# A change to a kernel

A Trainium2 kernel in raw Bass. Each change is traced through the code before it is run; then its result is given, and at the end why.

## The inputs

From the reference program:

~~~python
D_MODEL = 1024
BATCH = 1
SEQ = 1024
DEPTH = 1
HEAD_DIM = 64
ATTN_GROUPS = ((128, 1), (512, 4), (2048, 16))
HEADS_PER_GROUP = 4
N_ATTN_HEADS = HEADS_PER_GROUP * len(ATTN_GROUPS)
ATTN_WIDTH = N_ATTN_HEADS * HEAD_DIM
ATTN_OUT_WIDTH = HEADS_PER_GROUP * HEAD_DIM
LRU_WIDTH = D_MODEL
LRU_BLOCKS = 16
LRU_BLOCK_WIDTH = LRU_WIDTH // LRU_BLOCKS
LRU_C = 8.0
CONV_WIDTH = 4
N_EXPERTS = 16
CAPACITY_FACTOR = 2
EXPERT_FF = 2 * D_MODEL
ROPE_THETA = 10000.0
NORM_EPS = 1e-6
NEG_INF = -1e30
IN_WIDTH = 3 * ATTN_WIDTH + 2 * LRU_WIDTH + 2 * D_MODEL
IN_SPLITS = (ATTN_WIDTH, 2 * ATTN_WIDTH, 3 * ATTN_WIDTH, 3 * ATTN_WIDTH + LRU_WIDTH,
             3 * ATTN_WIDTH + 2 * LRU_WIDTH, 3 * ATTN_WIDTH + 2 * LRU_WIDTH + D_MODEL)
kernel_name = 'hybrid_dilated_attn_rglru_ec_moe_block'
~~~

The reference program's inputs, by name, type and shape:

~~~text
x: float32 [1, 1024, 1024]
c: float32 [1, 1024]
positions: int32 [1, 1024]
w_ada: float32 [1, 1024, 6144]
b_ada: float32 [1, 6144]
norm1_w: float32 [1, 1024]
w_in: float32 [1, 1024, 6400]
q_norm_w: float32 [1, 12, 64]
k_norm_w: float32 [1, 12, 64]
conv_w: float32 [1, 4, 1, 1024]
conv_b: float32 [1, 1024]
lru_w_a: float32 [1, 2, 16, 64, 64]
lru_b_a: float32 [1, 2, 1024]
lru_w_x: float32 [1, 2, 16, 64, 64]
lru_b_x: float32 [1, 2, 1024]
lru_lambda: float32 [1, 2, 1024]
w_attn_branch: float32 [1, 256, 1024]
w_lru_branch: float32 [1, 1024, 1024]
w_out: float32 [1, 1024, 1024]
norm2_w: float32 [1, 1024]
w_router: float32 [1, 1024, 16]
w_gate: float32 [1, 16, 1024, 2048]
w_up: float32 [1, 16, 1024, 2048]
w_down: float32 [1, 16, 2048, 1024]
~~~

## The kernel

This version passes the check below. Parts that the changes do not touch are left out, as marked.

~~~python
from contextlib import ExitStack
import numpy as np
import concourse.bass as bass
from concourse import mybir
P = 128
F32 = mybir.dt.float32
F32R = mybir.dt.float32r
I32 = mybir.dt.int32
U32 = mybir.dt.uint32
ALU = mybir.AluOpType
ACT = mybir.ActivationFunctionType
AX = mybir.AxisListType
D = 1024
T = 1024
KC = D // P
TT = T // P
HALF = 512
HD = 64
GROUPS = 3
ROWS = 32
SLOTS = 4
AW = GROUPS * SLOTS * HD
# ... lines 23 to 25 left out
CAP = 2 * T // E
EPS = 1e-6
NEG = -1e30
UNIT = 256
RAW = 3
IN_Q, IN_K, IN_V = 0, AW, 2 * AW
# ... lines 32 to 36 left out
KEYS = G0_KEYS + 2 * G12_KEYS
M0_PAD = P + 3
CONV = 4
C_ID = 0
C_ONE = C_ID + P
C_EPS = C_ONE + 1
C_SEL = C_EPS + 1
# ... lines 44 to 54 left out
def constants():
# ... lines 56 to 58 left out
    c[:, C_ONE] = 1.0
    c[:, C_SEL + ROWS - 2:C_SEL + ROWS] = (p[:, None] // HD == np.arange(2)[None, :]) / HD
    half = HD // 2
    c[:, C_SIGN] = np.where(p % HD < half, -1.0, 1.0)
# ... lines 63 to 71 left out
    c[:, C_PI2] = np.pi / 2
    return c
def fetch_plan():
    plan = [("ada", u, "dve") for u in range(8)]
    ada = lambda u: ("ada", u, "dve")
# ... lines 77 to 83 stand in the diff
        plan += [("ga", n, "dve"), ("gl", n, "dve"), ("attn", n, "pe")]
    plan += [("out", n, "dve") for n in range(4)]
    return plan
class Build:
    def __init__(self, nc, ctx, dram):
# ... lines 89 to 104 stand in the diff
        self.hi_ready = self.sem("hi_ready")
        self.split_ready = self.sem("split_ready")
        self.pair_done = self.sem("pair_done")
        self.out_hi = self.sem("out_hi")
        self.out_read = self.sem("out_read")
        self.issued = 0
    def rings(self, ctx, place):
        self.raw = place.rearrange("p (s n) -> p s n", s=RAW)
        self.hi = self.sb("hi_ring", [P, 2, D], F32R, ctx)
        self.lo = self.sb("lo_ring", [P, 2, D], F32R, ctx)
    def sb(self, name, shape, dt=F32, ctx=None):
        return (ctx or self.ctx).enter_context(self.nc.sbuf_tensor(name, shape, dt))
# ... lines 117 to 120 left out
    def source(self, kind, n):
        d = self.dram
        w_in = d["w_in"][0].rearrange("(c p) n -> p c n", p=P)
        rows = lambda w: w.rearrange("(c p) n -> p c n", p=P)
        cols = lambda w, start: w[:, :, start:start + UNIT]
        if kind == "ada":
            return cols(rows(d["w_ada"][0]), n * UNIT)
        if kind == "qk":
# ... lines 129 to 134 stand in the diff
        if kind == "lru":
            return rows(d["w_lru_branch"][0])[:, 4 * (n % 2):4 * (n % 2) + 4, n // 4 * HALF:(n // 4 + 1) * HALF]
        if kind == "attn":
            return cols(rows(d["w_attn_branch"][0]), n * UNIT)
        return rows(d["w_out"][0])[:, 2 * n:2 * n + 2, :]
    def unit(self, kind, n):
# ... lines 141 to 147 stand in the diff
    def fetch_until(self, sp, kind, n):
        self.fetch_count(sp, min(self.order[(kind, n)] + RAW + 1, len(self.plan)))
    def fetch_count(self, sp, total):
        while self.issued < total:
            u = self.issued
            k, m, _ = self.plan[u]
            if u >= RAW:
                group, count = self.freed_by[u - RAW]
                if group == "ada":
                    sp.wait_ge(self.ada_read, count)
# ... lines 158 to 164 stand in the diff
                for i, src in enumerate(self.source(k, m)):
                    sp.dma_start(self.item(k, m, i), src).then_inc(self.raw_in[u % RAW], 16)
            else:
                sp.dma_start(self.unit(k, m), self.source(k, m)).then_inc(self.raw_in[u % RAW], 16)
            self.issued += 1
    def arrived(self, eng, kind, n):
        u = self.order[(kind, n)]
        fetches = sum(2 if k == "xy" else 1 for k, _, _ in self.plan[u % RAW:u + 1:RAW])
        eng.wait_ge(self.raw_in[u % RAW], 16 * fetches)
    def item(self, kind, n, i):
        raw = self.unit(kind, n)
        if kind == "xy":
            s = self.order[(kind, n)] % RAW
# ... lines 178 to 184 stand in the diff
        return raw[:, :, i * P:(i + 1) * P]
# ... lines 186 to 198 stand in the diff
        self.nc.scalar.activation(self.shaped(self.hi, kind, k % 2), self.item(kind, n, i),
# ... lines 200 to 205 stand in the diff
                                     ALU.subtract).then_inc(self.split_ready, 1)
    def project(self, out2, kind, n, i, moving_hi, moving_lo):
        k = self.items[(kind, n)] + i
        self.nc.tensor.wait_ge(self.split_ready, k + 1)
        whi, wlo = (self.shaped(r, kind, k % 2) for r in (self.hi, self.lo))
        for half in range(2):
            cols = slice(half * HALF, (half + 1) * HALF)
# ... lines 213 to 217 left out
        last.then_inc(self.pair_done, 1)
# ... lines 219 to 226 left out
def out_high(b, act, g, n):
    b.arrived(act, "out", n)
    b.nc.scalar.activation(g.h_hi[:, 2 * n:2 * n + 2, :], b.unit("out", n), ACT.Copy).then_inc(b.out_hi, 1)
def out_low(b, dve, g, n):
    dve.wait_ge(b.out_hi, n + 1)
    b.nc.vector.tensor_tensor(g.h_lo[:, 2 * n:2 * n + 2, :], b.unit("out", n),
                              g.h_hi[:, 2 * n:2 * n + 2, :].bitcast(F32), ALU.subtract).then_inc(b.out_read, 1)
def ada_unit(b, dve, chain, u, acc, acc_free, cact):
    b.arrived(dve, "ada", u)
    if u >= 2:
        dve.wait_ge(acc_free, u - 1)
    w = b.unit("ada", u)
    a = acc[:, u % 2, :]
    chain(b.nc.vector.tensor_scalar(a, w[:, 0, :], cact[:, 0:1], None, ALU.mult))
    for c in range(1, KC):
        ins = b.nc.vector.scalar_tensor_tensor(out=a, in0=w[:, c, :], scalar=cact[:, c:c + 1], in1=a,
                                               op0=ALU.mult, op1=ALU.add)
        if c < KC - 1:
            chain(ins)
    ins.then_inc(b.ada_read, 1)
def ada_sum(b, pe, u, acc, acc_free, ps_mod, ones_col):
    pe.wait_ge(b.ada_read, u + 1)
    for i in range(2):
        last = b.nc.tensor.matmul(ps_mod[:, 2 * u + i:2 * u + i + 1], acc[:, u % 2, i * P:(i + 1) * P],
                                  ones_col, start=True, stop=True)
    last.then_inc(acc_free, 1)
def stage_norm(b, g):
    nc, d = b.nc, b.dram
    with ExitStack() as ctx:
# ... lines 256 to 260 left out
        xt_ps, h_hi, h_lo = b.sem("xt_ps"), b.sem("h_hi"), b.sem("h_lo")
# ... lines 262 to 272 left out
        ps_mod = b.ps("ps_mod0", [P, HALF], ctx)
        ps_x = b.ps("ps_x", [P, 4, HALF], ctx)
        const, par_a, par_b, mod, cact, acc = g.const, g.par_a, g.par_b, g.mod, g.cact, g.acc
# ... lines 276 to 278 left out
        def _(sp):
            sp.dma_start(const[:, 0:C_SEL], d["const"][:, 0:C_SEL]).then_inc(const_in, 16)
# ... lines 281 to 285 left out
            sp.dma_start(const[:, C_SEL:], d["const"][:, C_SEL:]).then_inc(rest_in, 16)
            b.fetch_until(sp, "ada", 7)
        @block.scalar
        def _(act):
# ... lines 290 to 300 left out
            nc.scalar.activation(cact[:, :], ps_par[:, 2 * P:2 * P + KC], ACT.Silu).then_inc(silu_ready, 1)
            for tile, at, ap in parts:
                n = ap.shape[0] // P
                act.dma_start(tile[at:at + n, :], rows(ap)).then_inc(rows_in, 16)
# ... lines 305 to 312 left out
            nc.scalar.activation(std[:, :], ss[:, :], ACT.Sqrt, scale=1.0 / D,
                                 bias=const[:, C_EPS:C_EPS + 1]).then_inc(std_ready, 1)
# ... lines 315 to 320 left out
            for j in range(0, 2 * KC, 2):
                c = j // 2
                act.wait_ge(xt_ps, j + 2)
                if j >= 4:
                    act.wait_ge(h_lo, j - 2)
# ... lines 326 to 328 left out
                nc.scalar.activation(g.h_hi[:, c, 0:HALF], h32[:, j % 4, :], ACT.Copy).then_inc(h_hi, 1)
                act.wait_ge(h32_act, c + 1)
                nc.scalar.activation(g.h_hi[:, c, HALF:T], h32[:, (j + 1) % 4, :], ACT.Copy).then_inc(h_hi, 1)
        def low(dve, j):
            c, cols = j // 2, slice(j % 2 * HALF, (j % 2 + 1) * HALF)
            dve.wait_ge(h_hi, j + 1)
            nc.vector.tensor_tensor(g.h_lo[:, c, cols], h32[:, j % 4, :], g.h_hi[:, c, cols].bitcast(F32),
                                    ALU.subtract).then_inc(h_lo, 1)
        @block.vector
        def _(dve):
            chain = Chain(dve, link)
            dve.wait_ge(silu_ready, 1)
            for u in range(8):
                ada_unit(b, dve, chain, u, acc, g.acc_free, cact)
# ... lines 343 to 348 left out
            for i in range(2):
                b.split_low(dve, "qk", 0, i)
            dve.wait_ge(rest_in, 16)
            dve.wait_ge(par_ready, 2)
            dve.wait_ge(g.acc_free, 8)
            chain(nc.vector.tensor_tensor(mod[:, 0:16], ps_mod[:, 0:16], par_a[:, A_BADA:A_BADA + 16], ALU.add))
            nc.vector.scalar_tensor_tensor(out=mod[:, 8:16], in0=mod[:, 8:16], scalar=1.0, in1=par_a[:, A_N1:A_N1 + 8],
                                           op0=ALU.add, op1=ALU.mult).then_inc(mod_ready, 1)
            dve.wait_ge(mod_ready, 1)
            def modulate(c):
                j = 2 * c
                dve.wait_ge(xt_ps, j + 1)
                if j >= 4:
                    dve.wait_ge(h_lo, j - 3)
                nc.vector.tensor_scalar(h32[:, j % 4, :], ps_x[:, j % 4, :], mod[:, 8 + c:9 + c],
                                        mod[:, c:c + 1], ALU.mult, ALU.add).then_inc(h32_dve, 1)
# ... lines 365 to 372 left out
        def _(pe):
            pe.wait_ge(const_in, 16)
            pe.wait_ge(c_in, 16)
            nc.tensor.transpose(ps_par[:, 2 * P:2 * P + KC], rows_a[A_C:A_C + KC, :],
                                const[0:KC, C_ID:C_ID + KC]).then_inc(c_ps, 1)
            for u in range(6):
                ada_sum(b, pe, u, acc, g.acc_free, ps_mod, const[:, C_ONE:C_ONE + 1])
            pe.wait_ge(rows_in, 16 * 10)
            pe.wait_ge(silu_ready, 1)
            nc.tensor.transpose(ps_par[:, 0:A_END], rows_a[:, :], const[0:A_END, C_ID:C_ID + A_END])
            nc.tensor.transpose(ps_par[:, P:P + B_END], rows_b[:, :],
                                const[0:B_END, C_ID:C_ID + B_END]).then_inc(par_ps, 1)
            for u in (6, 7):
                ada_sum(b, pe, u, acc, g.acc_free, ps_mod, const[:, C_ONE:C_ONE + 1])
            for j in range(2 * KC):
# ... lines 388 to 390 left out
                for i in range(4):
                    t = 4 * half + i
                    pe.wait_ge(xn_ready, TT)
                    last = nc.tensor.transpose(ps_x[:, j % 4, i * P:(i + 1) * P], x[:, t, c * P:(c + 1) * P],
                                               const[:, C_ID:C_ID + P])
                last.then_inc(xt_ps, 1)
def stage_qkv(b, g):
# ... lines 398 to 404 stand in the diff
        rot_read, rotated = b.sem("rot_read"), b.sem("qk_rotated")
        std_ready, inverted, rstd_hi, rstd_lo = b.sem("qk_std"), b.sem("qk_rstd"), b.sem("rstd_hi"), b.sem("rstd_lo")
        spread_ps, normalised = b.sem("spread_ps"), b.sem("qk_normalised")
        v_ps, v_read, link, mod_ready = b.sem("v_ps"), b.sem("v_read"), b.sem("qkv_link"), b.sem("mod_ready")
        rot = b.sb("rotated", [P, T], ctx=ctx)
# ... lines 410 to 416 stand in the diff
        pos = g.attn_t[:, 0, :].bitcast(I32)
        ps_a = b.ps("ps_proj", [P, 4, HALF], ctx)
        ps_s = b.ps("ps_headsums", [P, 2, HALF], ctx)
        ps_r = b.ps("ps_spread", [P, HALF], ctx)
        ps_mod = b.ps("ps_mod1", [P, HALF], ctx)
        const, par_a, mod, cact, acc = g.const, g.par_a, g.mod, g.cact, g.acc
# ... lines 423 to 428 stand in the diff
        block = ctx.enter_context(nc.Block())
# ... lines 430 to 436 stand in the diff
            for at in (0, ROWS):
                nc.scalar.activation(head_rows[at:at + ROWS, :, :],
                                     const[at:at + ROWS, C_ID + at:C_ID + at + n_heads].unsqueeze(2).to_broadcast(
                                         [ROWS, n_heads, HD]), ACT.Copy).then_inc(rstd_hi, 1)
            act.wait_ge(folded, 1)
            nc.scalar.activation(sin[:, :], angle[:, :], ACT.Sin, scale=const[:, C_SIGN:C_SIGN + 1]).then_inc(trig, 1)
            nc.scalar.activation(cos[:, :], angle[:, :], ACT.Abs).then_inc(trig, 1)
            act.wait_ge(trig, 2)
            nc.scalar.activation(cos[:, :], cos[:, :], ACT.Sin, scale=-1.0,
                                 bias=const[:, C_PI2:C_PI2 + 1]).then_inc(trig, 1)
            for j in range(n_qk):
                act.wait_ge(b.pair_done, item(j) + 1)
# ... lines 449 to 456 left out
                if j + 2 < n_qk:
                    b.split_high(act, "qk", (j + 2) // 2, j % 2)
                else:
                    b.split_high(act, "v", 0, j % 2)
# ... lines 461 to 463 left out
                for n in range(4):
                    dst, src = slice(32 * n, 32 * n + 32), slice(32 * (n ^ 1), 32 * (n ^ 1) + 32)
                    act.dma_start(swapped[dst, :], raw_qk[src, j % 2, :]).then_inc(swap_in, 16)
            act.wait_ge(rotated, n_qk)
            act.wait_ge(sum_done, n_qk)
# ... lines 469 to 483 stand in the diff
            two_pi = 2 * np.pi
            c1 = 6.28125
            c2 = float(np.round((two_pi - c1) * 2 ** 21) / 2 ** 21)
            c3 = two_pi - c1 - c2
            magic = 1.5 * 2 ** 23
            dve.wait_ge(pos_in, 16)
            chain(nc.vector.tensor_copy(angle[:, :], pos[:, :]))
            chain(nc.vector.tensor_scalar(angle[:, :], angle[:, :], const[:, C_FREQ:C_FREQ + 1], None, ALU.mult))
            chain(nc.vector.tensor_scalar(turns[:, :], angle[:, :], 1 / two_pi, magic, ALU.mult, ALU.add))
            chain(nc.vector.tensor_scalar(turns[:, :], turns[:, :], magic, None, ALU.subtract))
            for part in (c1, c2, c3):
                chain(nc.vector.scalar_tensor_tensor(out=angle[:, :], in0=turns[:, :], scalar=-part,
                                                     in1=angle[:, :], op0=ALU.mult, op1=ALU.add))
# ... lines 497 to 500 left out
            def rotate(j):
# ... lines 502 to 505 left out
                nc.vector.tensor_tensor(rot[:, :], swapped[:, :], sin[:, :], ALU.mult).then_inc(rot_read, 1)
                chain(nc.vector.tensor_tensor(raw, raw, cos[:, :], ALU.mult))
                dve.wait_ge(rot_read, j + 1)
                nc.vector.tensor_tensor(place(j), rot[:, :], raw, ALU.add).then_inc(rotated, 1)
            for j in range(n_qk):
                if j >= 1:
                    rotate(j - 1)
                ada_unit(b, dve, chain, 8 + j, acc, g.acc_free, cact)
                if j + 2 < n_qk:
                    b.split_low(dve, "qk", (j + 2) // 2, j % 2)
                else:
                    b.split_low(dve, "v", 0, j % 2)
            rotate(n_qk - 1)
            dve.wait_ge(std_ready, 1)
            nc.vector.reciprocal(rstd[:, :], rstd[:, :]).then_inc(inverted, 1)
# ... lines 521 to 540 stand in the diff
            nc.vector.scalar_tensor_tensor(out=mod[:, 32:40], in0=mod[:, 32:40], scalar=1.0,
                                           in1=par_a[:, A_N2:A_N2 + 8], op0=ALU.add,
                                           op1=ALU.mult).then_inc(mod_ready, 1)
        @block.tensor
        def _(pe):
            def head_sums(j):
                pe.wait_ge(sq_ready, 2 * j + 1)
                at = C_SEL + ROWS - 2 - 2 * j
                for h in range(2):
                    last = nc.tensor.matmul(ps_s[0:ROWS, h, :], const[:, at:at + ROWS], square[:, halves[h]],
                                            start=(j == 0), stop=(j == n_qk - 1))
                last.then_inc(sum_done, 1)
            b.project(proj_out(0), "qk", 0, 0, g.h_hi, g.h_lo)
            for j in range(n_qk):
                if j + 1 < n_qk:
                    if j:
                        pe.wait_ge(sq_ready, 2 * j)
                    b.project(proj_out(j + 1), "qk", (j + 1) // 2, (j + 1) % 2, g.h_hi, g.h_lo)
                head_sums(j)
                ada_sum(b, pe, 8 + j, acc, g.acc_free, ps_mod, const[:, C_ONE:C_ONE + 1])
            def spread_one(m):
                j, h = divmod(m, 2)
                if m == 0:
                    pe.wait_ge(rstd_lo, 1)
                if m >= 3:
# ... lines 566 to 599 stand in the diff
    n_units = len(units)
    with ExitStack() as ctx:
        s_ps, s_read, max_ready, p_ready = b.sem("s_ps"), b.sem("s_read"), b.sem("max_ready"), b.sem("p_ready")
        t_ps, t_read_act, t_read_dve = b.sem("t_ps"), b.sem("t_read_act"), b.sem("t_read_dve")
        pv_done, o_read, link = b.sem("pv_done"), b.sem("o_read"), b.sem("attn_link")
        prob = b.sb("prob", [P, 2, KEYS], ctx=ctx)
        prob_t = b.sb("prob_t", [P, KEYS], ctx=ctx)
        stat = b.sb("stat", [P, 4, 6], ctx=ctx)
        attn = g.acc
        ps_s = b.ps("ps_s", [P, 3, HALF], ctx)
        ps_t = b.ps("ps_t", [P, 3, HALF], ctx)
        ps_o = b.ps("ps_o", [P, 2, HALF], ctx)
        const = g.const
        flat_s = ps_s[:, :, :].rearrange("p a n -> p (a n)")
        flat_t = ps_t[:, :, :].rearrange("p a n -> p (a n)")
        ident = const[:, C_ID:C_ID + P]
# ... lines 616 to 618 left out
        def heads(first, group, s):
            base = HD * (s % 2)
            return g.qk(first + 2 * group + s // 2)[base:base + HD, :]
        @block.tensor
        def _(pe):
            def scores(u):
# ... lines 625 to 627 left out
                for group in range(GROUPS):
                    q = classes(heads(0, group, s))[:, c, i * P:(i + 1) * P]
                    k = heads(QK_CHUNKS, group, s)
                    if group == 0:
                        at = 384 * i
                        parts = [(0, k[:, at:at + HALF]), (HALF, k[:, at + HALF:at + G0_KEYS])]
                    else:
                        parts = [((G0_KEYS, 2 * HALF)[group - 1], classes(k)[:, c, :])]
# ... lines 636 to 652 left out
                                               attn[:, tile % 2, ch * P:(ch + 1) * P], ident)
                return last
            def values(u):
                c, i, s = units[u]
                pe.wait_ge(t_read_act, u + 1)
# ... lines 658 to 667 stand in the diff
                if step < n_units:
                    scores(step)
                if 1 <= step <= n_units:
                    transpose(step - 1)
                if step >= 2:
# ... lines 673 to 676 left out
        def _(act):
            def evacuate(u):
# ... lines 679 to 681 left out
                nc.scalar.activation(prob_t[:, 0:HALF], ps_t[:, 0, :], ACT.Copy).then_inc(t_read_act, 1)
            for i in range(2):
                b.split_high(act, "xy", 0, i)
# ... lines 685 to 692 left out
        def _(dve):
            chain = Chain(dve, link)
            def maximum(u):
# ... lines 696 to 703 left out
                for n, (dst, src, width, mask) in enumerate(parts):
                    ins = nc.vector.tensor_tensor_reduce(
                        out=prob[:, u % 2, dst:dst + width], in0=flat_s[:, src:src + width],
                        in1=const[:, mask:mask + width], scale=HD ** -0.5,
                        scalar=st[:, n - 1:n] if n else -3e38, op0=ALU.add, op1=ALU.max,
                        accum_out=st[:, n:n + 1])
                    if n < 2:
                        chain(ins)
                ins.then_inc(s_read, 1)
                dve.wait_ge(s_read, u + 1)
                nc.vector.tensor_scalar(st[:, 3:4], st[:, 2:3], -1.0, None, ALU.mult).then_inc(max_ready, 1)
            def attn_evacuate(tile):
                c, i = divmod(tile, 2)
                out = g.attn_t[:, :, :].rearrange("p a (j r) -> p a r j", r=4)[:, :, c, i * P:(i + 1) * P]
                return nc.vector.tensor_copy(out, ps_t[:, 2, P:3 * P].rearrange("p (a n) -> p a n", a=2))
            def evacuate(u):
# ... lines 720 to 724 left out
                nc.vector.tensor_copy(prob_t[:, HALF:KEYS], flat_t[:, HALF:KEYS]).then_inc(t_read_dve, 1)
            def normalise(u):
                tile, s = divmod(u, SLOTS)
                st = stat[:, u % 4, :]
                dve.wait_ge(pv_done, u + 1)
                chain(nc.vector.reciprocal(st[:, 5:6], st[:, 4:5]))
                nc.vector.tensor_scalar(attn[:, tile % 2, s * HD:(s + 1) * HD], ps_o[:, u % 2, 0:HD],
                                        st[:, 5:6], None, ALU.mult).then_inc(o_read, 1)
# ... lines 733 to 743 left out
def stage_lru(b, g):
    nc, d = b.nc, b.dram
    with ExitStack() as ctx:
# ... lines 747 to 782 left out
        def _(act):
            link = Chain(act, link_act)
            def gate_weights(j):
# ... lines 786 to 788 left out
                nc.scalar.activation(wg_hi[:, :, :], wg[:, :, :], ACT.Copy).then_inc(sem["wg_hi"], 1)
            def conv_high(j):
# ... lines 791 to 793 left out
                nc.scalar.activation(xc_hi[:, :], xc[:, j % 2, :], ACT.Copy).then_inc(sem["xc_hi"], 1)
            def gelu(j):
                act.wait_ge(b.pair_done, item(j, 1) + 1)
# ... lines 797 to 841 left out
        def _(dve):
            link = Chain(dve, link_dve)
            def conv(j):
                dve.wait_ge(b.pair_done, item(j, 0) + 1)
# ... lines 846 to 864 left out
            def before_root(j, way, a2, z, tanh, ix):
                dve.wait_ge(sem[a2], j + 1)
                nc.vector.scalar_tensor_tensor(out=root[:, way, :], in0=recur[:, way, :], scalar=1.0,
                                               in1=root[:, way, :], op0=ALU.add, op1=ALU.mult).then_inc(sem[z], 1)
                dve.wait_ge(sem[tanh], 2 * j + 2)
                nc.vector.scalar_tensor_tensor(out=inp[:, way, :], in0=inp[:, way, :], scalar=1.0,
                                               in1=xc[:, j % 2, :], op0=ALU.add, op1=ALU.mult).then_inc(sem[ix], 1)
            def after_root(j, way, root_done, ix, u):
                dve.wait_ge(sem[root_done], j + 1)
                dve.wait_ge(sem[ix], j + 1)
                nc.vector.scalar_tensor_tensor(out=inp[:, way, :], in0=inp[:, way, :], scalar=0.5,
                                               in1=root[:, way, :], op0=ALU.mult, op1=ALU.mult).then_inc(sem[u], 1)
# ... lines 877 to 892 left out
            nc.vector.tensor_scalar(half_bias[:, :], par[:, B_BA:B_BA + 32], 0.5, None,
                                    ALU.mult).then_inc(sem["decay"], 1)
# ... lines 895 to 903 left out
            for j in range(KC):
# ... lines 905 to 923 left out
                nc.vector.tensor_tensor(g.lru_t[:, j, :], g.lru_t[:, j, :], h, ALU.mult).then_inc(sem["lru_done"], 1)
# ... lines 925 to 952 left out
def stage_merge(b, g):
    nc = b.nc
    with ExitStack() as ctx:
# ... lines 956 to 963 left out
        ps_a = lambda i: ps_b[:, 2 * i:2 * i + 2, :]
# ... lines 965 to 974 left out
        def piece_free(eng, k):
            if k >= 2 and k % 2 == 0:
                eng.wait_ge(piece_done, k // 2)
            elif k >= 2:
                eng.wait_ge(b.pair_done, lru_item(k - 2) + 1)
        def leave(eng, step, banks, copy):
            o, h = steps[step]
            for n in banks:
                if n < 3:
                    eng.wait_ge(step_ps, 3 * step + n + 1)
                else:
                    eng.wait_ge(b.pair_done, lru_item(KC * step + KC - 1) + 1)
# ... lines 987 to 991 left out
        def _(act):
            copy = lambda dst, src: nc.scalar.activation(dst, src, ACT.Copy).then_inc(left_act, 1)
            for k in range(n_pieces):
# ... lines 995 to 997 left out
                nc.scalar.activation(piece_hi[:, k % 2, :], piece(k), ACT.Copy).then_inc(piece_hi_ready, 1)
# ... lines 999 to 1003 left out
            for n in range(pairs):
                for q in range(4):
                    act.wait_ge(b.pair_done, item(n, q) + 1)
# ... lines 1007 to 1016 left out
        def _(dve):
# ... lines 1018 to 1031 left out
            for n in range(pairs):
# ... lines 1033 to 1040 left out
                for i in range(2):
                    c = 2 * n + i
                    dve.wait_ge(gate_tanh, 4 * n + 3 + i)
                    nc.vector.scalar_tensor_tensor(out=gate(2 + i), in0=gate(2 + i), scalar=1.0, in1=g.merged[:, c, :],
                                                   op0=ALU.add, op1=ALU.mult).then_inc(lru_gated, 1)
                    dve.wait_ge(branch_ps, c + 1)
                    nc.vector.scalar_tensor_tensor(out=gate(i), in0=gate(i), scalar=1.0, in1=flat(ps_a(i)),
                                                   op0=ALU.add, op1=ALU.mult).then_inc(attn_read, 1)
# ... lines 1049 to 1052 left out
        def _(pe):
            for k in range(n_pieces):
                step, c = divmod(k, KC)
                if k % 2 == 0:
                    pe.wait_ge(b.split_ready, lru_item(k) + 1)
# ... lines 1058 to 1068 left out
                last.then_inc(piece_done if k % 2 == 0 else b.pair_done, 1)
            for n in range(pairs):
# ... lines 1071 to 1090 left out
                pe.sem_inc(b.raw_pe, 1)
def stage_out(b, g, out, h2_dram):
    nc, d = b.nc, b.dram
    with ExitStack() as ctx:
# ... lines 1095 to 1101 left out
        spare = g.lru_t
# ... lines 1103 to 1111 left out
        const, mod = g.const, g.mod
# ... lines 1113 to 1149 left out
        def _(act):
# ... lines 1151 to 1155 left out
            def m_high(t):
                if t >= 2:
                    act.wait_ge(sem["mix_ps"], t - 1)
                nc.scalar.activation(m_hi[:, t % 2, :, :], g.merged[:, :, t * P:(t + 1) * P],
                                     ACT.Copy).then_inc(sem["m_hi"], 1)
# ... lines 1161 to 1167 left out
            for t in range(TT):
# ... lines 1169 to 1175 left out
                nc.scalar.activation(stat[:, t % 2, 1:2], stat[:, t % 2, 0:1], ACT.Sqrt, scale=1.0 / D,
                                     bias=const[:, C_EPS:C_EPS + 1]).then_inc(sem["std"], 1)
# ... lines 1178 to 1182 left out
                nc.scalar.activation(h2_t[:, :, :].rearrange("p c n -> p (c n)"), flat_tr,
                                     ACT.Copy).then_inc(sem["tr_read"], 1)
# ... lines 1185 to 1188 left out
            nc.scalar.activation(aff, flat_tr[0:2 * E, 0:HALF], ACT.Copy).then_inc(sem["aff_ready"], 1)
            act.wait_ge(sem["mix_ps"], TT)
            for n in range(SPLIT_AHEAD):
                act.wait_ge(g.tile_in[n], 16)
                for i in range(2):
                    nc.scalar.activation(half(tile_hi[:, n, :], i), half(raw_tile(g, n), i), ACT.Copy).then_inc(g.hi_ready, 1)
# ... lines 1195 to 1203 left out
        def _(dve):
            chain = Chain(dve, link)
# ... lines 1206 to 1239 left out
            nc.vector.tensor_tensor(by_tile, by_tile, soft[:, 2, :].unsqueeze(2).to_broadcast([P, TT, E]),
                                    ALU.mult).then_inc(sem["affinity"], 1)
# ... lines 1242 to 1319 left out
TILES = [("gate", 0), ("up", 0), ("gate", 1), ("up", 1), ("gate", 2), ("up", 2), ("down", 0),
         ("gate", 3), ("up", 3), ("down", 1), ("down", 2), ("down", 3)]
NT = len(TILES)
QUARTER = FF // 4
TILE = KC * QUARTER
RAW_TILES = 6
# ... lines 1326 to 1328 left out
TURNS = {2: 0, 4: 1, 7: 2, 8: "x", 9: 3}
# ... lines 1330 to 1337 left out
def fetch_tile(d, g, sp, e, t, lo_ready=None, split=None):
    kind, q = TILES[t]
# ... lines 1340 to 1345 left out
    if split is not None:
        sp.wait_ge(lo_ready, 2 * split)
    sp.dma_start(dst, src).then_inc(g.tile_in[t % RAW_TILES], 16)
def stage_experts(b, g, out, h2_dram):
    nc, d = b.nc, b.dram
    with ExitStack() as ctx:
# ... lines 1352 to 1357 left out
        h_hi, h_lo = b.sb("moe_h_hi", [P, 4, 4, P], F32R, ctx), b.sb("moe_h_lo", [P, 4, 4, P], F32R, ctx)
# ... lines 1359 to 1374 left out
        at = {name: t for t, name in enumerate(TILES)}
# ... lines 1376 to 1382 left out
        def _(sp):
# ... lines 1384 to 1386 left out
            def expert(e, last=False):
                for t in range(FETCHED_AHEAD, NT if last else NT + FETCHED_AHEAD):
                    split = e * NT + t - RAW_TILES + 1
# ... lines 1390 to 1394 left out
        def _(act):
            def high(e, t):
# ... lines 1397 to 1399 left out
                for i in range(2):
                    nc.scalar.activation(half(w_hi[:, t % 2, :], i), half(raw_tile(g, t), i), ACT.Copy).then_inc(hi_ready, 1)
            def turn(count, what):
                src, hi, _ = turn_view(what)
                act.wait_ge(turned, count)
                nc.scalar.activation(hi, src, ACT.Copy).then_inc(turn_hi, 1)
            act.wait_ge(gate2_ps, 1)
            nc.scalar.activation(gate2[:, :], flat_down, ACT.Copy).then_inc(gate2_ready, 1)
            turn(1, "x")
            def expert(e, last=False):
                for t, (kind, q) in enumerate(TILES):
                    if not last or t + SPLIT_AHEAD < NT:
                        high(e, t + SPLIT_AHEAD)
                    if t in TURNS and not (last and TURNS[t] == "x"):
                        count = turns_before(e, TURNS[t]) + 1
# ... lines 1415 to 1422 left out
        def _(dve):
# ... lines 1424 to 1428 left out
            def turn(count, what):
                src, hi, lo = turn_view(what)
                dve.wait_ge(turn_hi, count)
                nc.vector.tensor_tensor(lo, src, hi.bitcast(F32), ALU.subtract).then_inc(turn_lo, 1)
            turn(1, "x")
            def expert(e, last=False):
                for t, (kind, q) in enumerate(TILES):
                    if kind == "up":
                        dve.wait_ge(tile_done, e * NT + t + 1)
                        dve.wait_ge(silu_ready, e * 4 + q + 1)
                        nc.vector.tensor_tensor(hidden[:, :], hidden[:, :], up_bank(q), ALU.mult).then_inc(hidden_ready, 1)
                    if not last or t + SPLIT_AHEAD < NT:
                        low(e, t + SPLIT_AHEAD)
                    if t in TURNS and not (last and TURNS[t] == "x"):
                        count = turns_before(e, TURNS[t]) + 1
# ... lines 1444 to 1457 left out
        def _(pool):
# ... lines 1459 to 1463 left out
            for e in range(E):
# ... lines 1465 to 1470 left out
                pool.sem_inc(y_free, 1)
# ... lines 1472 to 1476 left out
        def _(pe):
# ... lines 1478 to 1494 left out
            def expert(e, last=False):
                pe.wait_ge(turn_lo, e * 5 + 1)
                for t, (kind, q) in enumerate(TILES):
# ... lines 1498 to 1501 left out
                    for i in range(2):
                        pe.wait_ge(lo_ready, e * (2 * NT) + 2 * t + i + 1)
                        if kind == "down":
                            for c in range(2 * i, 2 * i + 2):
                                for n in range(2):
                                    ins = product(ps_down[:, n, :], h_hi[:, q, c, :], h_lo[:, q, c, :], t, c,
                                                  slice(c * D + n * HALF, c * D + (n + 1) * HALF),
                                                  q == 0 and c == 0, q == 3 and c == 3)
                        else:
                            bank = gate_bank(q) if kind == "gate" else up_bank(q)
                            for c in range(4 * i, 4 * i + 4):
                                ins = product(bank, x_hi[:, c, :], x_lo[:, c, :], t, c,
                                              slice(c * QUARTER, (c + 1) * QUARTER), c == 0, c == KC - 1)
# ... lines 1515 to 1532 left out
INPUTS = ["x", "c", "positions", "w_ada", "b_ada", "norm1_w", "w_in", "q_norm_w", "k_norm_w", "conv_w",
          "conv_b", "lru_w_a", "lru_b_a", "lru_w_x", "lru_b_x", "lru_lambda", "w_attn_branch",
          "w_lru_branch", "w_out", "norm2_w", "w_router", "w_gate", "w_up", "w_down", "const"]
def program(nc, dram, out, debug=None):
    with ExitStack() as ctx:
        b = Build(nc, ctx, dram)
        g = Shared()
        g.const = b.sb("const", [P, C_END])
        g.par_a, g.par_b = b.sb("par_a", [P, A_END]), b.sb("par_b", [P, B_END])
        g.mod, g.cact, g.acc = b.sb("mod", [P, 48]), b.sb("silu_c", [P, KC]), b.sb("acc", [P, 2, UNIT])
        g.acc_free = b.sem("acc_free")
        g.slot_gate, g.slot_token = b.sb("slot_gate", [P, E]), b.sb("slot_token", [P, E], U32)
        g.tiles = b.sb("tiles", [P, EARLY_TILES, TILE])
        g.tile_in = [b.sem(f"moe_tile_in{s}") for s in range(RAW_TILES)]
        flat_tiles = g.tiles[:, :, :].rearrange("p s n -> p (s n)")
        ring_end = RAW * KC * UNIT
        g.area = flat_tiles[:, ring_end:]
        g.h_hi, g.h_lo = b.sb("h_hi", [P, KC, T], F32R), b.sb("h_lo", [P, KC, T], F32R)
        g.hi_ready, g.lo_ready = b.sem("moe_hi_ready"), b.sem("moe_lo_ready")
        with ExitStack() as mixer:
            b.rings(mixer, flat_tiles[:, 0:ring_end])
            g.attn_t = b.sb("attn_t", [P, 2, T], ctx=mixer)
            stage_norm(b, g)
            with ExitStack() as qkv:
# ... lines 1557 to 1563 stand in the diff
            with ExitStack() as banks:
                g.ps_proj = b.ps("ps_projected", [P, 4, HALF], banks)
                stage_lru(b, g)
                g.merged = g.area[:, 0:KC * T].rearrange("p (c n) -> p c n", n=T)
                stage_merge(b, g)
            if debug: debug("merge", b, g)
            h2_dram = nc.dram_tensor("h2_rows", (T, D), F32).ap()
# ... lines 1571 to 1574 left out
def kernel(**inputs):
# ... lines 1576 to 1579 left out
    for name in INPUTS:
        a = constants() if name == "const" else np.ascontiguousarray(inputs[name])
        arrays[f"in_{name}"] = a
        dram[name] = nc.dram_tensor(f"in_{name}", a.shape, mybir.dt.from_np(a.dtype), kind="ExternalInput").ap()
    out = nc.dram_tensor("out_x", (1, T, D), F32, kind="ExternalOutput").ap()
# ... lines 1585 to 1587 left out
~~~

## The check

Each version is built for the chip and then run in the instruction-level simulator with its race detector on. The run must end, and the outputs must be finite and agree with the reference within bounds. A version can fail by a data race, a semaphore race, a deadlock, NaN or inf, wrong values, a read of memory that it has not written, or a refusal by the build. The simulator fills memory that was never written with NaN and refuses most reads of bytes that still belong to an earlier tile. The race detector takes semaphore waits and drains, with what follows from them, as order. Queue order serves between TensorE's matmuls and transposes, except in the row-tile case below; on another engine it does not order a compute instruction's write after an earlier compute instruction's read, whatever the distance. It also counts as data races, when nothing orders them, two engines on one PSUM bank and 32-partition quadrant, reads included; two matmuls from different row tiles of one tiling mode into one bank and quadrant; and two Pool instructions in which different Q7 cores both read or both write the same 16 partitions, the cores being counted from each operand's start partition. A wait on an engine's compute instruction covers its earlier compute instructions. Most reads of SBUF or PSUM bytes last written under another tensor's name are refused, padding included.

## Change 1, to the kernel above

~~~diff
--- before.py
+++ after.py
@@ -77,7 +77,7 @@
     plan += [("qk", 0, "dve"), ada(8)]
     for n in range(1, 6):
         plan += [("qk", n, "dve"), ada(7 + 2 * n), ada(8 + 2 * n)]
-    plan += [("v", 0, "dve"), ada(19), ada(20), ("v", 1, "dve"), ada(21), ("v", 2, "dve"), ada(22), ada(23)]
+    plan += [("v", 0, "dve"), ada(19), ada(20), ("vv", 0, "dve"), ("vv", 1, "dve"), ada(21), ada(22), ada(23)]
     plan += [("xy", n, "dve") for n in range(KC)]
     plan += [("ga", 0, "dve")] + [("lru", n, "dve") for n in range(8)] + [("gl", 0, "dve"), ("attn", 0, "pe")]
     for n in range(1, 4):
@@ -89,16 +89,23 @@
         self.nc, self.ctx, self.dram = nc, ctx, dram
         self.plan = fetch_plan()
         self.order = {(k, n): u for u, (k, n, _) in enumerate(self.plan)}
-        split_kinds = ("qk", "v", "xy", "ga", "gl", "lru", "out")
+        split_kinds = ("qk", "v", "vv", "xy", "ga", "gl", "lru", "out")
         self.items = {}
         counts = {"ada": 0, "split": 0, "pe": 0}
         self.freed_by = []
         for kind, n, reader in self.plan:
             group = "ada" if kind == "ada" else "split" if kind in split_kinds else "pe"
             if group == "split":
-                self.items[(kind, n)] = 2 * counts["split"]
-            counts[group] += 1
-            self.freed_by.append((group, counts[group]))
+                self.items[(kind, n)] = counts["split"]
+                counts["split"] += 2
+                if (kind, n) == ("vv", 1):
+                    self.items[("vv", 2)] = counts["split"]
+                    counts["split"] += 2
+                again = 4 if (kind, n) == ("vv", 0) else 0
+                self.freed_by.append((group, self.items[(kind, n)] + 2 + again))
+            else:
+                counts[group] += 1
+                self.freed_by.append((group, counts[group]))
         self.raw_in = [self.sem(f"raw_in{s}") for s in range(RAW)]
         self.ada_read = self.sem("ada_read")
         self.raw_pe = self.sem("raw_pe")
@@ -129,6 +136,8 @@
             return cols(w_in, (IN_Q if n < 3 else IN_K) + (n % 3) * UNIT)
         if kind == "xy":
             return [w_in[:, :, start + n * P:start + (n + 1) * P] for start in (IN_XR, IN_YR)]
+        if kind == "vv":
+            return w_in[:, 4 * n:4 * n + 4, IN_V + UNIT:IN_V + 3 * UNIT]
         if kind in ("v", "ga", "gl"):
             start = {"v": IN_V, "ga": IN_GA, "gl": IN_GL}[kind]
             return cols(w_in, start + n * UNIT)
@@ -141,7 +150,7 @@
         s = self.order[(kind, n)] % RAW
         if kind == "out":
             return self.raw[:, s, :].rearrange("p (c n) -> p c n", c=2)
-        if kind == "lru":
+        if kind in ("lru", "vv"):
             return self.raw[:, s, :].rearrange("p (c n) -> p c n", c=4)
         c = 2 if kind == "attn" else KC
         return self.raw[:, s, 0:c * UNIT].rearrange("p (c n) -> p c n", c=c)
@@ -158,7 +167,7 @@
                 elif k == "out" and self.plan[u - RAW][0] == "out":
                     sp.wait_ge(self.out_read, 1)
                 elif group == "split":
-                    sp.wait_ge(self.split_ready, 2 * count)
+                    sp.wait_ge(self.split_ready, count)
                 else:
                     sp.wait_ge(self.raw_pe, count)
             if k == "xy":
@@ -178,7 +187,7 @@
             return self.raw[:, s, i * D:(i + 1) * D].rearrange("p (c n) -> p c n", c=KC)
         if kind == "v":
             return raw[:, 4 * i:4 * i + 4, :]
-        if kind == "lru":
+        if kind in ("lru", "vv"):
             return raw[:, 2 * i:2 * i + 2, :]
         if kind == "out":
             return raw[:, i, :]
@@ -186,13 +195,15 @@
     def shaped(self, ring, kind, slot):
         if kind == "v":
             return ring[:, slot, :].rearrange("p (c n) -> p c n", c=4)
-        if kind == "lru":
+        if kind in ("lru", "vv"):
             return ring[:, slot, :].rearrange("p (c n) -> p c n", c=2)
         if kind == "out":
             return ring[:, slot, :]
         return ring[:, slot, :].rearrange("p (c n) -> p c n", c=KC)
     def split_high(self, act, kind, n, i):
         k = self.items[(kind, n)] + i
+        if (kind, n) == ("vv", 2):
+            n = 0
         self.arrived(act, kind, n)
         if k >= 2:
             act.wait_ge(self.pair_done, k - 1)
@@ -200,6 +211,8 @@
                                   ACT.Copy).then_inc(self.hi_ready, 1)
     def split_low(self, dve, kind, n, i):
         k = self.items[(kind, n)] + i
+        if (kind, n) == ("vv", 2):
+            n = 0
         dve.wait_ge(self.hi_ready, k + 1)
         self.nc.vector.tensor_tensor(self.shaped(self.lo, kind, k % 2), self.item(kind, n, i),
                                      self.shaped(self.hi, kind, k % 2).bitcast(F32),
@@ -398,7 +411,9 @@
     nc, d = b.nc, b.dram
     n_qk = 2 * QK_CHUNKS
     n_heads = 2 * n_qk
-    n_v = GROUPS * TT
+    n_spread = 2 * n_qk
+    vv_steps = [(r, m, t) for r in range(2) for m in ((0, 1, 2, 3) if r == 0 else (2, 3, 4, 5)) for t in range(4)]
+    vv_last = (3, 5)
     with ExitStack() as ctx:
         pos_in, folded, trig = b.sem("pos_in"), b.sem("folded"), b.sem("trig")
         sq_ready, sum_done, swap_in = b.sem("sq_ready"), b.sem("head_sums"), b.sem("swap_in")
@@ -410,7 +425,7 @@
         rstd = rot[0:ROWS, :]
         r_split = b.sb("rstd_split", [2 * ROWS, T], F32R, ctx)
         head_rows = b.sb("head_rows", [2 * ROWS, n_heads, HD], F32R, ctx)
-        spare = g.v[:, :, :, :].rearrange("p g t n -> p (g t n)").rearrange("p (s n) -> p s n", n=T)
+        spare = g.v[:, :].rearrange("p (s n) -> p s n", n=T)
         cos, sin, square, turns, raw_qk = (spare[:, 0, :], spare[:, 1, :], spare[:, 2, :], spare[:, 3, :],
                                            spare[:, 4:6, :])
         angle, swapped = rot, turns
@@ -423,6 +438,8 @@
         proj_out = lambda j: ps_a[:, 2 * (j % 2):2 * (j % 2) + 2, :].rearrange("p a n -> p (a n)")
         spread = [ps_r[:, :], ps_s[:, 0, :], ps_s[:, 1, :]]
         lag = 6
+        vv_item = lambda m: b.items[("vv", m // 2)] + m % 2
+        vv_chunk = lambda m: 2 * (m % 4)
         item = lambda j: b.items[("qk", j // 2)] + j % 2
         place = g.qk
         halves = [slice(0, HALF), slice(HALF, T)]
@@ -430,7 +447,7 @@
         @block.sync
         def _(sp):
             sp.dma_start(pos[:, :], d["positions"].to_broadcast([P, T])).then_inc(pos_in, 16)
-            b.fetch_until(sp, "v", 2)
+            b.fetch_until(sp, "vv", 1)
             b.fetch_until(sp, "ada", 23)
         @block.scalar
         def _(act):
@@ -469,15 +486,24 @@
             nc.scalar.activation(rstd[:, :], ps_s[0:ROWS, :, :].rearrange("p a n -> p (a n)"), ACT.Sqrt,
                                  bias=const[0:ROWS, C_EPS:C_EPS + 1]).then_inc(std_ready, 1)
             act.wait_ge(rotated, n_qk)
-            for at in range(n_v):
-                act.wait_ge(v_ps, at + 1)
-                nc.scalar.activation(g.v[:, at // TT, at % TT, :], ps_a[:, at % 4, 0:UNIT], ACT.Copy).then_inc(v_read, 1)
-                if at == lag - 4:
+            for t in range(TT):
+                act.wait_ge(v_ps, t + 1)
+                nc.scalar.activation(g.v0[:, t, :], ps_a[:, t % 4, 0:UNIT], ACT.Copy).then_inc(v_read, 1)
+                if t == lag - 4:
                     act.wait_ge(inverted, 1)
                     nc.scalar.activation(r_split[0:ROWS, :], rstd[:, :], ACT.Copy).then_inc(rstd_hi, 1)
-                if at % TT == TT - 1 and at < n_v - 1:
-                    for i in range(2):
-                        b.split_high(act, "v", at // TT + 1, i)
+            for i in range(2):
+                b.split_high(act, "vv", 0, i)
+            for i in range(2):
+                b.split_high(act, "vv", 1, i)
+            for t in range(4):
+                act.wait_ge(v_ps, TT + t + 1)
+                nc.scalar.activation(g.v12[:, t, :], ps_a[:, t, :], ACT.Copy).then_inc(v_read, 1)
+            for i in range(2):
+                b.split_high(act, "vv", 2, i)
+            for t in range(4):
+                act.wait_ge(v_ps, TT + 4 + t + 1)
+                nc.scalar.activation(g.v12[:, 4 + t, :], ps_a[:, t, :], ACT.Copy).then_inc(v_read, 1)
         @block.vector
         def _(dve):
             chain = Chain(dve, link)
@@ -521,20 +547,25 @@
             dve.wait_ge(rstd_hi, 3)
             nc.vector.tensor_tensor(r_split[ROWS:2 * ROWS, :], rstd[:, :], r_split[0:ROWS, :].bitcast(F32), ALU.subtract).then_inc(rstd_lo, 1)
             dve.wait_ge(rotated, n_qk)
-            for at in range(n_v + lag):
-                m = at - lag
-                if m >= 0:
-                    j, h = divmod(m, 2)
-                    dve.wait_ge(spread_ps, m + 1)
-                    qk = place(j)[:, halves[h]]
-                    nc.vector.tensor_tensor(qk, qk, spread[m % 3], ALU.mult).then_inc(normalised, 1)
-                if at in (TT - 1, 2 * TT - 1):
-                    n = at // TT
-                    for i in range(2):
-                        b.split_low(dve, "v", n + 1, i)
-                    ada_unit(b, dve, chain, 20 + n, acc, g.acc_free, cact)
-                elif at in (2 * TT + 2, 2 * TT + 4):
-                    ada_unit(b, dve, chain, 22 + (at - 2 * TT - 2) // 2, acc, g.acc_free, cact)
+            def normalise(m):
+                j, h = divmod(m, 2)
+                dve.wait_ge(spread_ps, m + 1)
+                qk = place(j)[:, halves[h]]
+                nc.vector.tensor_tensor(qk, qk, spread[m % 3], ALU.mult).then_inc(normalised, 1)
+            for m in range(TT - lag):
+                normalise(m)
+            ada_unit(b, dve, chain, 20, acc, g.acc_free, cact)
+            for i in range(2):
+                b.split_low(dve, "vv", 0, i)
+            for k, (r, m, t) in enumerate(vv_steps):
+                if TT - lag + k < n_spread:
+                    normalise(TT - lag + k)
+                if (r, m, t) in ((0, 0, 3), (0, 1, 3)):
+                    b.split_low(dve, "vv", 1, m)
+                if (r, m, t) in ((1, 2, 3), (1, 3, 3)):
+                    b.split_low(dve, "vv", 2, m - 2)
+                if (r, m, t) in ((0, 0, 1), (0, 2, 1), (1, 4, 2)):
+                    ada_unit(b, dve, chain, {0: 21, 2: 22, 4: 23}[m], acc, g.acc_free, cact)
             dve.wait_ge(g.acc_free, 24)
             chain(nc.vector.tensor_tensor(mod[:, 16:48], ps_mod[:, 16:48], par_a[:, A_BADA + 16:A_BADA + 48],
                                           ALU.add))
@@ -566,34 +597,51 @@
                     pe.wait_ge(normalised, m - 2)
                 two = head_rows[:, 2 * j:2 * j + 2, :].rearrange("p h n -> p (h n)")
                 nc.tensor.matmul(spread[m % 3], two, r_split[:, halves[h]], start=True, stop=True).then_inc(spread_ps, 1)
-            for at in range(n_v):
-                n, t = divmod(at, TT)
-                k = b.items[("v", n)]
-                pe.wait_ge(b.split_ready, k + 2)
-                if at >= 4:
-                    pe.wait_ge(v_read, at - 3)
+            k = b.items[("v", 0)]
+            pe.wait_ge(b.split_ready, k + 2)
+            for t in range(TT):
+                if t >= 4:
+                    pe.wait_ge(v_read, t - 3)
                 for c in range(KC):
-                    def tok(h):
-                        if n == 0:
-                            return h[:, c, t * P:(t + 1) * P]
-                        by_class = h[:, c, :].rearrange("p (j r) -> p r j", r=4)
-                        return by_class[:, t // 2, (t % 2) * P:(t % 2 + 1) * P]
+                    tok = lambda h: h[:, c, t * P:(t + 1) * P]
                     w = lambda ring: b.shaped(ring, "v", (k + c // 4) % 2)[:, c % 4, :]
                     for m, (a, r) in enumerate(((g.h_hi, b.hi), (g.h_lo, b.hi), (g.h_hi, b.lo))):
-                        last = nc.tensor.matmul(ps_a[:, at % 4, 0:UNIT], tok(a), w(r),
+                        last = nc.tensor.matmul(ps_a[:, t % 4, 0:UNIT], tok(a), w(r),
                                                 start=(c == 0 and m == 0), stop=(c == KC - 1 and m == 2))
                 last.then_inc(v_ps, 1)
                 if t == TT - 1:
-                    pe.wait_ge(v_ps, at + 1)
+                    pe.wait_ge(v_ps, TT)
                     pe.sem_inc(b.pair_done, 2)
-                if at >= lag:
-                    spread_one(at - lag)
-                if at in (TT + 2, 2 * TT + 2):
-                    ada_sum(b, pe, 20 + at // TT - 1, acc, g.acc_free, ps_mod, const[:, C_ONE:C_ONE + 1])
-            for m in range(n_v - lag, n_v):
-                spread_one(m)
-            for u in (22, 23):
-                ada_sum(b, pe, u, acc, g.acc_free, ps_mod, const[:, C_ONE:C_ONE + 1])
+                if t >= lag:
+                    spread_one(t - lag)
+            ada_sum(b, pe, 20, acc, g.acc_free, ps_mod, const[:, C_ONE:C_ONE + 1])
+            for k, (r, m, t) in enumerate(vv_steps):
+                if t == 0:
+                    pe.wait_ge(b.split_ready, vv_item(m) + 1)
+                first, final = m == (0, 2)[r], m == vv_last[r]
+                if first:
+                    pe.wait_ge(v_read, TT - 3 + 4 * r + t)
+                tile = 4 * r + t
+                for c in range(2):
+                    chunk = vv_chunk(m) + c
+                    def tok(h):
+                        by_class = h[:, chunk, :].rearrange("p (j r) -> p r j", r=4)
+                        return by_class[:, tile // 2, (tile % 2) * P:(tile % 2 + 1) * P]
+                    w = lambda ring: b.shaped(ring, "vv", vv_item(m) % 2)[:, c, :]
+                    for x, (a, y) in enumerate(((g.h_hi, b.hi), (g.h_lo, b.hi), (g.h_hi, b.lo))):
+                        last = nc.tensor.matmul(ps_a[:, t, :], tok(a), w(y), start=(first and c == 0 and x == 0),
+                                                stop=(final and c == 1 and x == 2))
+                if final:
+                    last.then_inc(v_ps, 1)
+                    if t == 3:
+                        pe.wait_ge(v_ps, TT + 4 * r + 4)
+                        pe.sem_inc(b.pair_done, 1)
+                elif t == 3 and (r, m) not in ((0, 2), (0, 3)):
+                    last.then_inc(b.pair_done, 1)
+                if TT - lag + k < n_spread:
+                    spread_one(TT - lag + k)
+                if (r, m, t) in ((0, 1, 1), (0, 3, 1), (1, 5, 1)):
+                    ada_sum(b, pe, {1: 21, 3: 22, 5: 23}[m], acc, g.acc_free, ps_mod, const[:, C_ONE:C_ONE + 1])
 def stage_attention(b, g):
     nc = b.nc
     units = [(c, i, s) for c in range(4) for i in range(2) for s in range(SLOTS)]
@@ -658,10 +706,12 @@
                 pe.wait_ge(t_read_dve, u + 1)
                 if u >= 2:
                     pe.wait_ge(o_read, u - 1)
-                tiles = [(0, 3 * i + n) for n in range(5)] + [(1, 2 * c), (1, 2 * c + 1), (2, 2 * c), (2, 2 * c + 1)]
-                for n, (group, t) in enumerate(tiles):
-                    last = nc.tensor.matmul(ps_o[:, u % 2, 0:HD], prob_t[:, n * P:(n + 1) * P],
-                                            g.v[:, group, t, s * HD:(s + 1) * HD],
+                head = slice(s * HD, (s + 1) * HD)
+                tiles = [g.v0[:, 3 * i + n, head] for n in range(5)]
+                for group in range(2):
+                    tiles += [g.v12[:, 2 * c + n, group * UNIT + s * HD:group * UNIT + (s + 1) * HD] for n in range(2)]
+                for n, v in enumerate(tiles):
+                    last = nc.tensor.matmul(ps_o[:, u % 2, 0:HD], prob_t[:, n * P:(n + 1) * P], v,
                                             start=(n == 0), stop=(n == len(tiles) - 1))
                 last.then_inc(pv_done, 1)
             for step in range(n_units + 2):
@@ -1557,7 +1607,9 @@
                 in_area = (EARLY_TILES * TILE - ring_end) // T
                 k_rest = b.sb("k_rest", [P, 2 * QK_CHUNKS - in_area, T], ctx=qkv)
                 g.qk = lambda n: g.area[:, n * T:(n + 1) * T] if n < in_area else k_rest[:, n - in_area, :]
-                g.v = b.sb("v", [P, GROUPS, TT, UNIT], ctx=qkv)
+                g.v = b.sb("v", [P, GROUPS * TT * UNIT], ctx=qkv)
+                g.v0 = g.v[:, 0:TT * UNIT].rearrange("p (t n) -> p t n", n=UNIT)
+                g.v12 = g.v[:, TT * UNIT:].rearrange("p (t n) -> p t n", n=2 * UNIT)
                 stage_qkv(b, g)
                 stage_attention(b, g)
             g.lru_t = b.sb("lru_t", [P, KC, T], ctx=mixer)
~~~

### Trace

1. The diff, hunk by hunk.
- `fetch_plan`: the two later "v" fetches become `("vv", 0)` and `("vv", 1)`, and ada 21 to 23 all follow them.
- `Build.__init__`: items are numbered explicitly, a third item pair `("vv", 2)` has no fetch, and `freed_by` holds a split_ready total.
- `source`, `unit`, `item`, `shaped`: shapes for vv, 4 chunks by 512 columns per unit and 2 chunks per item.
- `fetch_count`: `split_ready, count` instead of `2 * count`.
- `split_high`, `split_low`: vv 2 re-reads the raw slot of vv 0.
- `stage_qkv` setup: `vv_steps`, `vv_last`, `n_spread`, and `spare` from a flat `g.v`.
- sync: fetch target vv 1.
- scalar: v0 evacuation, then v12 evacuations around the splits of vv 0, 1, 2.
- vector: `normalise`, split_low and ada units placed on `vv_steps`.
- tensor: v0 over 8 tiles, then 32 steps over four full banks; increments of v_ps and pair_done.
- `stage_attention`: reads `g.v0`, `g.v12`. `program`: flat `g.v` with the two views.

2. Plan positions. ada 0..7 are u=0..7; qk 0 is 8, ada 8 is 9; five triples fill 10..24. Then v 0 = 25, ada 19 = 26, ada 20 = 27, vv 0 = 28, vv 1 = 29, ada 21 = 30, ada 22 = 31, ada 23 = 32, xy 0 = 33. Slots (u % 3): v 0 in 1, ada 19 in 2, ada 20 in 0, vv 0 in 1, vv 1 in 2, ada 21 in 0, ada 22 in 1, ada 23 in 2.

3. Items. Six qk units take 0..11, v 0 takes 12, 13, vv 0 takes 14, 15, vv 1 takes 16, 17, vv 2 takes 18, 19, xy 0 starts at 20. `freed_by`: v 0 gives 14, vv 0 gives 14 + 2 + 4 = 20, vv 1 gives 18. For qk 0 the value is 2, the old `2 * 1`. The 20 for vv 0 is what a second read requires, since items 18 and 19 read that raw slot again.

4. Memory views. `g.v` stays 3*8*256 = 6144 floats per partition, so there is no growth. `spare` is six rows of 1024; v0 covers rows 0 and 1 (cos, sin), v12 rows 2 to 5. ACT writes them after `rotated, n_qk` and `sum_done, n_qk`, which cover the readers of cos, sin, swapped, raw_qk and square. Attention's `v12[:, 2 * c + n, group * UNIT + ...]` matches tile 4r + t and column halves for groups 1 and 2. All three views carry the name v.

5. PSUM in the vv part. At r=0, m=0 the wait is `v_read >= 5 + t`; bank t was last evacuated as v0 tile 4 + t, which is v_read 5 + t. At r=1, m=2 the wait is 9 + t, and evacuation t of round 0 gives 9 + t. Each bank is 512 fp32, one full bank. The accumulation groups sit in four different banks, with spreads in other banks. This holds.

6. Do the early fetches get through? ada 20 (u=27) needs ada 18 read; vv 0 (u=28) needs split_ready 14, given by v 0's split_low in the qk loop; vv 1 (u=29) needs ada_read 20, given at j=11. ada 21 (u=30) needs ada_read 21, given by DVE's `ada_unit(... 20 ...)` before the vv steps. All are met. In DVE's stream, split_low vv 0 needs hi_ready 15 and 16, and ACT gets there after eight v_ps and pair_done 14 from PE. PE's spreads 0 and 1 need only rstd_lo. No cycle so far.

7. ada 22 next. SP at u=31 looks at `freed_by[28]`, that is ("split", 20), and runs `sp.wait_ge(self.split_ready, count)` with 20 before the DMA into slot 1. Who raises split_ready to 20? Only `split_low`, on DVE: after vv 0 it is 16, after vv 1 it is 18, and 19 and 20 come from vv 2 at steps (1,2,3) and (1,3,3). Where does DVE consume ada 22? `if (r, m, t) in ((0, 0, 1), (0, 2, 1), (1, 4, 2))` with `{0: 21, 2: 22, 4: 23}`: at (0,2,1), k = 9. The vv 2 splits are at k = 19 and k = 23.

8. So at k = 9 DVE runs `b.arrived(dve, "ada", 22)`, a wait on raw_in[1] for every fetch of that slot through u=31. That last DMA is not issued until split_ready is 20. split_ready stands at 18, and its two missing increments are behind the blocked wait in DVE's own stream. `raw_in` counts 16 for each fetch in the slot, and the next fetch in slot 1 is u=34, behind u=31 on SP, so no other DMA can supply the count. SP and DVE wait on each other on every schedule.

9. A second suspicion: pair_done in the vv part. Increments: (0,0,3) +1, (0,1,3) +1, then at (0,3,3) `final` is true (`vv_last[0]` is 3), so `pe.sem_inc(b.pair_done, 1)` runs there too. The `(0, 3)` exclusion stands only in the `elif`. In round 1, m = 2, 3, 4 and 5 add four. That is 7 for 6 items. After round 0 the value is 14 + 3 = 17, and ACT's split_high for item 18 waits for `k - 1` = 17. It could overwrite hi slot 0 while PE still reads item 16 in (1,2,*): a data race, if reached.

10. Is that race reached before the hang? With DVE stuck at k = 9, normalise(0..11) are done, so normalised is 12. PE's spread_one(2 + k) waits for normalised m - 2: spread 14 at k = 12 needs 12 and passes; spread 15 at k = 13 needs 13 and blocks. That is (0,3,1), before the increment at (0,3,3). ACT sees v_ps 10 and blocks on 11, so it never starts split_high of vv 2. The race lies beyond the stop.

11. Other neighbours before k = 9: split_low vv 1 at k = 3 and 7 needs ACT's split_high for items 16 and 17, which wait for pair_done 15 and 16, given by PE at k = 3 and k = 7. PE's k = 4 waits for split_ready of item 15, done before the loop; k = 8 needs 17, from DVE k = 3. ada 21 at DVE k = 1 arrives as in step 6, and its ada_sum is at PE k = 5. These close.

12. Weighing. Two faults are found: the certain cycle of SP and DVE over slot 1 (ada 22 wants vv 0's slot freed, while freeing it follows ada 22 in DVE order), and the surplus pair_done that would race later. PE and ACT stop before the second can run, and no earlier fault shows in the printed lines. The forecast is a hang.

Verdict before the run: it deadlocks (chance of passing: 3 in 100).

### Result

The version deadlocked.

~~~text
DeadlockException: Deadlock detected!
simulate(): machine quiescent with 42 timeline(s) still parked — deadlock:
  core 0 I-1268: parked on SemWait { wait: SyncWait { sync_type: semaphore, id: 101, ant_name: Some("raw_in1"), wait_mode: sem_ge_imm, wait_value: Some(176), wait_reg: None }, receive_overhead_ns: 11 }
  core 0 I-2331: parked on SemWait { wait: SyncWait { sync_type: semaphore, id: 153, ant_name: Some("qk_normalised"), wait_mode: sem_ge_imm, wait_value: Some(13), wait_reg: None }, receive_overhead_ns: 29 }
~~~

## Trying a fix

Steps 7 and 8 found it: `raw_in1` at 176 is eleven fetches of slot 1, the last being ada 22 at u=31. Step 10 names the `qk_normalised` wait for 13, at spread 15. Ada 22 and its sum must follow the vv 2 splits. Step 9's surplus `pair_done` is mended too.

~~~diff
--- before.py
+++ after.py
@@ -565,6 +565,6 @@
                 if (r, m, t) in ((1, 2, 3), (1, 3, 3)):
                     b.split_low(dve, "vv", 2, m - 2)
-                if (r, m, t) in ((0, 0, 1), (0, 2, 1), (1, 4, 2)):
-                    ada_unit(b, dve, chain, {0: 21, 2: 22, 4: 23}[m], acc, g.acc_free, cact)
+                if (r, m, t) in ((0, 0, 1), (1, 4, 1), (1, 5, 1)):
+                    ada_unit(b, dve, chain, {0: 21, 4: 22, 5: 23}[m], acc, g.acc_free, cact)
             dve.wait_ge(g.acc_free, 24)
             chain(nc.vector.tensor_tensor(mod[:, 16:48], ps_mod[:, 16:48], par_a[:, A_BADA + 16:A_BADA + 48],
@@ -634,5 +634,5 @@
                 if final:
                     last.then_inc(v_ps, 1)
-                    if t == 3:
+                    if t == 3 and r == 1:
                         pe.wait_ge(v_ps, TT + 4 * r + 4)
                         pe.sem_inc(b.pair_done, 1)
@@ -641,6 +641,6 @@
                 if TT - lag + k < n_spread:
                     spread_one(TT - lag + k)
-                if (r, m, t) in ((0, 1, 1), (0, 3, 1), (1, 5, 1)):
-                    ada_sum(b, pe, {1: 21, 3: 22, 5: 23}[m], acc, g.acc_free, ps_mod, const[:, C_ONE:C_ONE + 1])
+                if (r, m, t) in ((0, 1, 1), (1, 4, 3), (1, 5, 3)):
+                    ada_sum(b, pe, {1: 21, 4: 22, 5: 23}[m], acc, g.acc_free, ps_mod, const[:, C_ONE:C_ONE + 1])
 def stage_attention(b, g):
     nc = b.nc
~~~

DVE now raises `split_ready` to 20 at k = 23 and wants ada 22 at k = 25 and ada 23 at k = 29. PE sums them at k = 27 and 31, after the `pair_done` increments that the vv 2 splits need. `pair_done` stands at 16 after round 0 and ends at 20, matching `xy` 0 at item 20. The remaining risk is a later left-out line that assumes the old item numbers, or a race the hang hid. Chance of passing: 87 in 100.

The patched version passed the check.

The run confirms that the two fetch waits, the moved sums and the new `pair_done` count work together; no run tested the `r == 1` hunk alone, and the patched version was not run on a chip. The patch cures the fault and keeps the second read of vv 0. It moves ada 22 on DVE from round 0 to round 1; ada 23 stood in round 1 already, and moves from k = 26 to k = 29. A fetch of its own for vv 2, placed in the plan right after vv 1, would by the same count also break the cycle, at the cost of one more fetch; that was not run.

## Why change 1 failed

The rule is in the code: a raw slot is refilled only once its last reader has counted, so a consumer of the refill has to come after that reader wherever both stand in one engine's stream. Before the change each `qk` and `v` unit was read in one pass, its slot was free after its own two items, and DVE finished its reads of that slot before it took the slot's next fetch. A chip would hang too: the waits are the program's own semaphores, and the Trainium skill's page "Debugging Trainium Hangs" lists unsatisfiable waits as a usual cause.

The surplus increment breaks a second rule, found by counting and not shown by a run: `split_high` takes `pair_done` as the number of finished items, so an item used in both rounds may count only after the second.

The trace in hindsight. Steps 7 and 8 decided it, and step 10 placed the stop of PE.

The second fault of step 9 holds by recount: seven increments of `pair_done` for six items. The deadlock came first, so the race was never run. The patched version does not have it: `if t == 3 and r == 1` leaves six. Step 4's cover of `raw_qk` rests in part on left-out lines of `stage_qkv`, such as the one that defines `raw` in `rotate`. The deadlock could not settle that step; the patched version, which keeps those views, passed with the race detector on.

To carry over. When a fetched slot gains a second, later read, find which fetch refills that slot three units on, here because `RAW` is 3, and check that neither its consumer nor the consumer of any fetch queued behind it on SP has to finish before the second read can run, in the same engine's order or through waits on another engine. Then count the increments of each shared counter against its items.
